# Transposing the first four MoBA heads' probabilities with VectorE blocks and a DRAM round trip, and moving both halves of the value product to one place

A Trainium2 kernel in raw Bass, reviewed for correctness before it was run.

## The reference

~~~python
import math
import jax, jax.numpy as jnp
from jax import lax
import numpy as np
D_MODEL = 1024
BATCH = 1
SEQ = 256
DEPTH = 1
RET_HEADS = 4
RET_QK_DIM = 64
RET_V_DIM = 128
RET_CHUNK = 128
RET_WIDTH = RET_HEADS * RET_V_DIM
MOBA_HEADS = 8
MOBA_HEAD_DIM = 64
MOBA_WIDTH = MOBA_HEADS * MOBA_HEAD_DIM
MOBA_BLOCK = 256
MOBA_TOPK = 3
MOBA_QBLOCK = 64
REL_BUCKETS = 32
REL_MAX_DIST = 128
D_FF = -(-8 * D_MODEL // (3 * 256)) * 256
MIX_WIDTH = RET_WIDTH + MOBA_WIDTH
IN_COLS = 2 * RET_HEADS * RET_QK_DIM + 2 * RET_WIDTH + 3 * MOBA_WIDTH
EPS = 1e-6
ROPE_BASE = 10000.0
kernel_name = "hybrid_retention_moba_sandwich_block"
def rmsnorm(x, g):
    xf = x.astype(jnp.float32)
    y = xf * lax.rsqrt(jnp.mean(xf * xf, axis=-1, keepdims=True) + EPS)
    return (y * g.astype(jnp.float32)).astype(x.dtype)
def head_rmsnorm(x):
    xf = x.astype(jnp.float32)
    return (xf * lax.rsqrt(jnp.mean(xf * xf, axis=-1, keepdims=True) + EPS)).astype(x.dtype)
def rotary(x):
    s, d = x.shape[1], x.shape[-1]
    half = d // 2
    inv_freq = ROPE_BASE ** (-jnp.arange(half, dtype=jnp.float32) / half)
    ang = jnp.arange(s, dtype=jnp.float32)[:, None] * inv_freq[None, :]
    cos = jnp.cos(ang)[None, :, None, :]
    sin = jnp.sin(ang)[None, :, None, :]
    xf = x.astype(jnp.float32)
    x1, x2 = xf[..., :half], xf[..., half:]
    return jnp.concatenate([x1 * cos - x2 * sin, x2 * cos + x1 * sin], axis=-1).astype(x.dtype)
def t5_bucket(rel):
    n = jnp.maximum(rel, 0)
    max_exact = REL_BUCKETS // 2
    is_small = n < max_exact
    nf = jnp.maximum(n, 1).astype(jnp.float32)
    large = max_exact + (jnp.log(nf / max_exact) / math.log(REL_MAX_DIST / max_exact)
                         * (REL_BUCKETS - max_exact)).astype(jnp.int32)
    large = jnp.minimum(large, REL_BUCKETS - 1)
    return jnp.where(is_small, n, large)
def retention(q, k, v):
    b, s, h, dk = q.shape
    dv = v.shape[-1]
    c = RET_CHUNK
    n = s // c
    def to_chunks(t):
        return t.astype(jnp.float32).reshape(b, n, c, h, t.shape[-1]).transpose(1, 0, 3, 2, 4)
    qc, kc, vc = to_chunks(q), to_chunks(k), to_chunks(v)
    log_gamma = jnp.log1p(-jnp.exp(jnp.linspace(math.log(1.0 / 32), math.log(1.0 / 512), RET_HEADS)))
    log_gamma = log_gamma.astype(jnp.float32)
    idx = jnp.arange(c, dtype=jnp.float32)
    diff = idx[:, None] - idx[None, :]
    intra_decay = jnp.where(diff >= 0, jnp.exp(jnp.maximum(diff, 0.0)[None] * log_gamma[:, None, None]), 0.0)
    q_decay = jnp.exp((idx + 1.0)[None, :] * log_gamma[:, None])
    k_decay = jnp.exp((c - 1.0 - idx)[None, :] * log_gamma[:, None])
    chunk_decay = jnp.exp(c * log_gamma)
    def step(state, inp):
        qi, ki, vi = inp
        scores = jnp.einsum('bhid,bhjd->bhij', qi, ki) * intra_decay[None]
        o = jnp.einsum('bhij,bhje->bhie', scores, vi)
        o = o + jnp.einsum('bhid,bhde->bhie', qi * q_decay[None, :, :, None], state)
        new_state = state * chunk_decay[None, :, None, None] + jnp.einsum(
            'bhjd,bhje->bhde', ki * k_decay[None, :, :, None], vi)
        return new_state, o
    state0 = jnp.zeros((b, h, dk, dv), jnp.float32)
    _, o = lax.scan(step, state0, (qc, kc, vc))
    return o.transpose(1, 0, 3, 2, 4).reshape(b, s, h, dv).astype(v.dtype)
def moba_attention(q, k, v, rel_bias):
    b, s, h, d = q.shape
    bs = MOBA_BLOCK
    nb = -(-s // bs)
    sp = nb * bs
    pad = sp - s
    def prep(t):
        return jnp.pad(t, ((0, 0), (0, pad), (0, 0), (0, 0))).transpose(0, 2, 1, 3)
    q, k, v = prep(q), prep(k), prep(v)
    kb = k.reshape(b, h, nb, bs, d)
    vb = v.reshape(b, h, nb, bs, d)
    k_mean = jnp.mean(kb.astype(jnp.float32), axis=3)
    gate = jnp.einsum('bhsd,bhnd->bhsn', q.astype(jnp.float32), k_mean)
    q_blk = jnp.arange(sp) // bs
    fully_past = jnp.arange(nb)[None, :] < q_blk[:, None]
    gate = jnp.where(fully_past[None, None], gate, -jnp.inf)
    topk = min(MOBA_TOPK, nb)
    vals, sel = lax.top_k(gate, topk)
    valid = jnp.isfinite(vals)
    sel = jnp.where(valid, sel, 0)
    bias_t = rel_bias.T.astype(jnp.float32)
    scale = d ** -0.5
    bi = jnp.arange(b)[:, None, None, None]
    hi = jnp.arange(h)[None, :, None, None]
    kidx = jnp.arange(bs)
    def query_block(start):
        qs = lax.dynamic_slice_in_dim(q, start, MOBA_QBLOCK, axis=2)
        sel_b = lax.dynamic_slice_in_dim(sel, start, MOBA_QBLOCK, axis=2)
        valid_b = lax.dynamic_slice_in_dim(valid, start, MOBA_QBLOCK, axis=2)
        qp = start + jnp.arange(MOBA_QBLOCK)
        k_sel = kb[bi, hi, sel_b]
        v_sel = vb[bi, hi, sel_b]
        s_sel = jnp.einsum('bhqd,bhqnkd->bhqnk', qs, k_sel).astype(jnp.float32) * scale
        kp_sel = sel_b[..., None] * bs + kidx
        bias_sel = bias_t[hi[..., None], t5_bucket(qp[None, None, :, None, None] - kp_sel)]
        s_sel = jnp.where(valid_b[..., None], s_sel + bias_sel, -jnp.inf)
        own = start // bs
        k_own = lax.dynamic_index_in_dim(kb, own, axis=2, keepdims=False)
        v_own = lax.dynamic_index_in_dim(vb, own, axis=2, keepdims=False)
        s_own = jnp.einsum('bhqd,bhkd->bhqk', qs, k_own).astype(jnp.float32) * scale
        rel_own = qp[:, None] - (own * bs + kidx)[None, :]
        bias_own = bias_t[:, t5_bucket(rel_own)]
        s_own = jnp.where(rel_own[None, None] >= 0, s_own + bias_own[None], -jnp.inf)
        logits = jnp.concatenate([s_sel.reshape(b, h, MOBA_QBLOCK, topk * bs), s_own], axis=-1)
        p = jax.nn.softmax(logits, axis=-1).astype(v.dtype)
        p_sel = p[..., :topk * bs].reshape(b, h, MOBA_QBLOCK, topk, bs)
        p_own = p[..., topk * bs:]
        return (jnp.einsum('bhqnk,bhqnkd->bhqd', p_sel, v_sel)
                + jnp.einsum('bhqk,bhkd->bhqd', p_own, v_own))
    starts = jnp.arange(sp // MOBA_QBLOCK) * MOBA_QBLOCK
    o = lax.map(query_block, starts)
    o = o.transpose(1, 2, 0, 3, 4).reshape(b, h, sp, d)[:, :, :s]
    return o.transpose(0, 2, 1, 3)
def setup_inputs(seed: int = 0) -> dict:
    key = jax.random.key(seed)
    ks = jax.random.split(key, 12)
    f32 = jnp.float32
    def w(k, shape, fan_in):
        return jax.random.normal(k, shape, f32) * fan_in ** -0.5
    def gain(k):
        return 1.0 + 0.02 * jax.random.normal(k, (DEPTH, D_MODEL), f32)
    return {
        "x": jax.random.normal(ks[0], (BATCH, SEQ, D_MODEL), f32),
        "w_in": w(ks[1], (DEPTH, D_MODEL, IN_COLS), D_MODEL),
        "w_out": w(ks[2], (DEPTH, MIX_WIDTH, D_MODEL), MIX_WIDTH),
        "pre_mix_norm": gain(ks[3]),
        "post_mix_norm": gain(ks[4]),
        "pre_ffn_norm": gain(ks[5]),
        "post_ffn_norm": gain(ks[6]),
        "rel_bias": 0.5 * jax.random.normal(ks[7], (REL_BUCKETS, MOBA_HEADS), f32),
        "w_gate": w(ks[8], (DEPTH, D_MODEL, D_FF), D_MODEL),
        "w_up": w(ks[9], (DEPTH, D_MODEL, D_FF), D_MODEL),
        "w_down": w(ks[10], (DEPTH, D_FF, D_MODEL), D_FF),
    }
def reference(x, w_in, w_out, pre_mix_norm, post_mix_norm, pre_ffn_norm, post_ffn_norm,
              rel_bias, w_gate, w_up, w_down):
    b, s, _ = x.shape
    sizes = [RET_HEADS * RET_QK_DIM, RET_HEADS * RET_QK_DIM, RET_WIDTH, RET_WIDTH,
             MOBA_WIDTH, MOBA_WIDTH, MOBA_WIDTH]
    split_at = np.cumsum(sizes)[:-1].tolist()
    for layer in range(DEPTH):
        h = rmsnorm(x, pre_mix_norm[layer])
        proj = h @ w_in[layer]
        rq, rk, rv, rg, mq, mk, mv = jnp.split(proj, split_at, axis=-1)
        rq = rotary(rq.reshape(b, s, RET_HEADS, RET_QK_DIM))
        rk = rotary(rk.reshape(b, s, RET_HEADS, RET_QK_DIM)) * (RET_QK_DIM ** -0.5)
        rv = rv.reshape(b, s, RET_HEADS, RET_V_DIM)
        ret = head_rmsnorm(retention(rq, rk, rv)).reshape(b, s, RET_WIDTH)
        ret = jax.nn.silu(rg) * ret
        moba = moba_attention(mq.reshape(b, s, MOBA_HEADS, MOBA_HEAD_DIM),
                              mk.reshape(b, s, MOBA_HEADS, MOBA_HEAD_DIM),
                              mv.reshape(b, s, MOBA_HEADS, MOBA_HEAD_DIM),
                              rel_bias).reshape(b, s, MOBA_WIDTH)
        mix = jnp.concatenate([ret, moba], axis=-1) @ w_out[layer]
        x = x + rmsnorm(mix, post_mix_norm[layer])
        h = rmsnorm(x, pre_ffn_norm[layer])
        f = (jax.nn.silu(h @ w_gate[layer]) * (h @ w_up[layer])) @ w_down[layer]
        x = x + rmsnorm(f, post_ffn_norm[layer])
    return x
_drawn_inputs = setup_inputs
def setup_inputs(seed=0):
    import zlib
    import numpy as np
    out = dict(_drawn_inputs(seed))
    spreads = {}
    factors = {'post_mix_norm': 3.484, 'pre_ffn_norm': 3.235, 'post_ffn_norm': 4.753}
    for name, (base, spread) in spreads.items():
        noise = np.random.default_rng([zlib.crc32(name.encode()), seed]).standard_normal(out[name].shape)
        drawn = base * np.exp(spread * noise) if base else spread * noise
        out[name] = __import__('jax').numpy.asarray(drawn.astype(out[name].dtype))
    for name, factor in factors.items():
        out[name] = (out[name] * factor).astype(out[name].dtype)
    return out
~~~

## The kernel before

This version passed the check below.

Parts that the change does not touch are left out, as marked.

~~~python
import math
from contextlib import ExitStack
import numpy as np
import concourse.bass as bass
from concourse import mybir
F32 = mybir.dt.float32
F32R = mybir.dt.float32r
BF16 = mybir.dt.bfloat16
ALU = mybir.AluOpType
ACT = mybir.ActivationFunctionType
AX_X = mybir.AxisListType.X
P = 128
D = 1024
S = 256
NT = S // P
NK = D // P
RH, RD, RV = 4, 64, 128
MH, MD = 8, 64
MB = MH * MD // P
IN_COLS = 2 * RH * RD + 2 * RH * RV + 3 * MH * MD
DFF = -(-8 * D // (3 * 256)) * 256
EPS = 1e-6
BUCKETS, MAX_DIST = 32, 128
CW = 512
UNIT = 1024
RQK_COL, RV_COL, RG_COL, MQ_COL, MK_COL, MV_COL = range(6)
ORDER = [MQ_COL, MK_COL, MV_COL, RQK_COL, RV_COL, RG_COL]
NG = IN_COLS // CW
UPG = NK * CW // UNIT
KPU = UNIT // CW
N_IN = NG * UPG
WOUT_K = [4, 5, 6, 7, 0, 1, 2, 3]
N_OUT = len(WOUT_K)
FG = 256
NF = DFF // FG
GU = NK * 2 * FG // UNIT
DN = FG * D // (P * UNIT)
PER = GU + DN
RAW = 6
RING = 8
DRING = 4
HALVED = 4
WARM = 10
LEAD = 4
LO_UNITS = {15: [], 16: [], 17: [], 18: [19, 20], 19: [21, 22], 20: [23, 24]}
HI_UNITS = {19: [], 20: [23, 24]}
MASKED = 1e30
B, Q = 32, 4
REV = 2 * P + S // 2
QK_T, S0, RQK_T = 9, 10, 18
RS_U = 20
RPV_SLOT = {21: [0, 1], 22: [2, 3]}
FOURS = [10, 14]
FOURS_T = [13, 18]
FOURS_PV = [14, 20]
EVAC = [15, 21]
EVAC_LO = [17, 21]
XG_U = 22
def backwards(ap):
    *outer, (step, n) = [list(d) for d in ap.ap]
    return bass.AP(ap.tensor, ap.offset + (n - 1) * step, [*outer, [-step, n]])
def hybrid_layer(nc, xt, x, g_post_mix, g_pre_ffn, g_post_ffn, rel_bias,
                 w_in, w_out, w_gu, w_dn, ident_c, rope_c, decay_c, bucket_c, bias_row, h_rows, out):
    with ExitStack() as ctx:
        def sb(name, shape, dt=F32, scope=ctx):
            return scope.enter_context(nc.sbuf_tensor(name, shape, dt))
        def sem(name):
            return ctx.enter_context(nc.semaphore(name))
        raw = sb("raw", [P, RAW, UNIT])
        w_hi = sb("w_hi", [P, RING, UNIT], F32R)
        w_lo = sb("w_lo", [P, RING, UNIT], F32R)
        a_hi = sb("a_hi", [P, NK, S], F32R)
# ... lines 73 to 90 left out
        RET_ = 4
        FACTORS = [(what, t) for what in (X_, RET_, MIX_, X1_, F_) for t in range(NT)]
        with ExitStack() as attn:
            rv = sb("rv", [P, NT, CW], scope=attn)
            decay = sb("decay", [P, RH, 3 * P], scope=attn)
            rope = sb("rope", [P, NT, 3, RD // 2], scope=attn)
            lmin = sb("lmin", [P, NT, MH], scope=attn)
            esum = sb("esum", [P, NT, MH], scope=attn)
            erec = sb("erec", [P, NT, MH], scope=attn)
            rms4 = sb("rms4", [P, NT, RH], scope=attn)
            rs4 = sb("rs4", [P, NT, RH], scope=attn)
            with ExitStack() as early:
                qn = sb("qn", [P, NT, CW], scope=early)
                kn = sb("kn", [P, NT, CW], scope=early)
                xT = sb("xT", [P, NK + NK * S], scope=early)
                rel = sb("rel", [BUCKETS + 1, MH], scope=early)
                bucket = sb("bucket", [BUCKETS + 1, REV], scope=early)
                brow = sb("brow", [MH, REV], scope=early)
            with ExitStack() as late:
                rot = sb("rot", [P, NT, CW], scope=late)
                rqk = sb("rqk", [P, RH + RH // 2, S], scope=late)
                rs = sb("rs", [P, RH, 3 * P], scope=late)
                with ExitStack() as mid:
                    bias = sb("bias", [P, MH, S], scope=mid)
                    qT = sb("qT", [P, MB, S], scope=mid)
                    kT = sb("kT", [P, MB, S], scope=mid)
                    pr = sb("pr", [P, 4, 3 * P], scope=mid)
                    pT = sb("pT", [P, 4, 3 * P], scope=mid)
                with ExitStack() as tail:
                    ret = sb("ret", [P, NT, CW], scope=tail)
                    gate = sb("gate", [P, NT, CW], scope=tail)
                    mix = sb("mix", [P, NT, D], scope=tail)
        with ExitStack() as ffn:
            d_hi = sb("d_hi", [P, DRING, UNIT], F32R, scope=ffn)
            d_lo = sb("d_lo", [P, DRING, UNIT], F32R, scope=ffn)
            h_hi = sb("h_hi", [P, NT, DN, P], F32R, scope=ffn)
            h_lo = sb("h_lo", [P, NT, DN, P], F32R, scope=ffn)
            sil = sb("sil", [P, NT, FG], scope=ffn)
# ... lines 129 to 133 left out
        bank01 = ctx.enter_context(nc.psum_tensor("bank01", [P, 2, CW], F32))
        bank23 = ctx.enter_context(nc.psum_tensor("bank23", [P, 2, CW], F32))
        bank45 = ctx.enter_context(nc.psum_tensor("bank45", [P, 2, CW], F32))
        bank67 = ctx.enter_context(nc.psum_tensor("bank67", [P, 2, CW], F32))
        pj = [bank01, bank23]
        wk = bank45
        po = bank67
        ro = bank01
        pm = [bank67, bank23]
        ph = bank45
        def pg(g0):
            return bank45 if g0 % 2 else bank01
        pt = {0: bank01, NF - 1: bank45}
        pf = [bank67, bank23]
# ... lines 148 to 181 left out
        k_nat = sem("k_nat")
        v_nat = sem("v_nat")
        pn_ready = sem("pn_ready")
        ahead_hi = sem("ahead_hi")
        ahead_lo = sem("ahead_lo")
        rv_nat = sem("rv_nat")
        rot_ready = sem("rot_ready")
        gate_ready = sem("gate_ready")
        q_turned = sem("q_turned")
        k_turned = sem("k_turned")
        r_turned = sem("r_turned")
        qT_ready = sem("qT_ready")
        kT_ready = sem("kT_ready")
        qT_odd = sem("qT_odd")
        kT_odd = sem("kT_odd")
        rT_ready = sem("rT_ready")
        s_done = sem("s_done")
        l_ready = sem("l_ready")
        p_ready = sem("p_ready")
        pt_done = sem("pt_done")
        pT_ready = sem("pT_ready")
        pv_done = sem("pv_done")
        rs_done = sem("rs_done")
        rs_ready = sem("rs_ready")
        ro_done = sem("ro_done")
        sq4_done = sem("sq4_done")
        ret_ready = sem("ret_ready")
        mix_ready = sem("mix_ready")
        mix_turned = sem("mix_turned")
# ... lines 211 to 235 left out
        def gu_n(g, s):
            return N_IN + N_OUT + GU + PER * (g - 1) + s
        def dn_n(g, j):
            if isinstance(g, int) and g == NF - 1:
                return N_IN + N_OUT + GU + PER * g + j
            return N_IN + N_OUT + GU + PER * g + GU + j
        assert PER == RAW
        def score_bank(h):
            n, j = divmod(h, 4)
            return (pj[1 - n] if j < 2 else wk)[:, j % 2, :]
        H = P // 2
        def from_half(banks, half):
            return banks[:, half, :].rearrange("p (t b i) -> p t b i", b=MB, i=H)
        def by_half(dst, half):
            return dst[:, :, :].rearrange("p b (t f i) -> p t b f i", f=2, i=H)[:, :, :, half, :]
        def turned_halves(h):
            banks = wk if h % 4 < 2 else po
            return banks[:, :, h % 2 * 3 * H:(h % 2 + 1) * 3 * H].rearrange("p f (n i) -> p n f i", i=H)
        def retention_bank(h):
            return [wk[:, 0, :], wk[:, 1, :], po[:, 0, :], ro[:, 0, :]][h]
        def po_heads(j):
            return po[:, j, :].rearrange("p (n i) -> p n i", i=P)
        def turned_heads(m, j):
            return m[:, 4 + 2 * j:6 + 2 * j, :].rearrange("p b (t i) -> p (b t) i", i=P)
        def gain(k):
            return xT[:, k:k + 1]
        def x_block(k):
            return xT[:, NK + k * S:NK + (k + 1) * S]
        def wait_x_block(eng, k):
            if k == 0:
# ... lines 266 to 270 left out
        def wait_factor(eng, what, t):
            eng.wait_ge(rstd_ready, FACTORS.index((what, t)) + 1)
        def wait_projection(eng, group, t):
            if t == 0:
# ... lines 275 to 294 left out
        def _(sp):
            def load(n, slot, src):
                if not (isinstance(n, int) and n < RAW):
                    sp.wait_ge(lo_ready, n - RAW + 1)
                sp.dma_start(raw[:, slot, :], src).then_inc(raw_loaded[slot], 16)
            def load_x(k0, k1, done):
                a, b = (NK + k0 * S if k0 else 0), NK + k1 * S
                sp.dma_start(xT[:, a:b], xt[:, a:b]).then_inc(done, 16)
            for n in range(N_IN):
                if 5 <= n < 5 + NT:
                    sp.dma_start(xs[:, n - 5, :], x[(n - 5) * P:(n - 4) * P, :]).then_inc(x_loaded[n - 5], 16)
                if n == 6:
                    sp.dma_start(ident[:, :], ident_c).then_inc(ident_loaded, 16)
                if n < HALVED:
                    for i in range(KPU):
                        sp.dma_start(raw[:, n, i * CW:(i + 1) * CW], w_in[n][:, i * CW:(i + 1) * CW]
                                     ).then_inc(raw_half[n] if i == 0 else raw_loaded[n], 16)
                        if n == 0:
                            load_x(i, i + 1, xt_first if i == 0 else xt_loaded[0])
                        elif i == 0:
                            load_x(KPU * n, KPU * (n + 1), xt_loaded[n])
                elif n < NK // KPU:
                    load_x(KPU * n, KPU * (n + 1), xt_loaded[n])
                    load(n, n % RAW, w_in[n])
                else:
                    load(n, n % RAW, w_in[n])
                if n == 12:
                    sp.dma_start(rope[:, :, :, :], rope_c).then_inc(rope_loaded, 16)
                if n == 15:
                    sp.dma_start(decay[:, :, :], decay_c).then_inc(decay_loaded, 16)
                if n == 16:
                    sp.dma_start(gp[:, :], g_pre_ffn.broadcast_to([P, D])).then_inc(gp_loaded, 16)
                if n == 18:
                    sp.dma_start(gm[:, :], g_post_mix.broadcast_to([P, D])).then_inc(gm_loaded, 16)
            for i in range(N_OUT):
                load(N_IN + i, (N_IN + i) % RAW, w_out[i])
            base = N_IN + N_OUT
            for s in range(GU):
                load(base + s, (base + s) % RAW, w_gu[s])
            def store_squares(g):
                sp.wait_ge(sq_ready, NT * g)
                sp.dma_start(h_rows, hid_sq[:, :, :, :].rearrange("p q t c -> p q (t c)")).then_inc(sq_stored, 16)
            def load_turned(g):
                sp.wait_ge(sq_stored, 16 * g)
                row = NT * DN * B
                for q in range(Q):
                    sp.dma_start(hid_T[q * B:(q + 1) * B, :, :, :].rearrange("p q n i -> p q (n i)"),
                                 bass.AP(h_rows.tensor, q * row, [[Q * row, B], [B * Q * row, Q], [1, row]])
                                 ).then_inc(hT_loaded, 16)
            def group(g, n0):
                for s in range(GU):
                    load(gu_n(g, s), (n0 + s) % RAW, w_gu[GU * g + s])
                if not (isinstance(g, int) and g <= 2):
                    store_squares(g - 2)
                for j in range(DN):
                    load(dn_n(g - 1, j), (n0 + GU + j) % RAW, w_dn[DN * (g - 1) + j])
                if not (isinstance(g, int) and g <= 2):
                    load_turned(g - 2)
            group(1, gu_n(1, 0))
            group(2, gu_n(2, 0))
            sp.wait_ge(gu_done, 1)
            sp.dma_start(gf[:, :], g_post_ffn.broadcast_to([P, D])).then_inc(gf_loaded, 16)
            with sp.Fori(3, NF - 1, 2) as g:
                group(g, gu_n(3, 0))
                group(g + 1, gu_n(4, 0))
            store_squares(NF - 2)
            for j in range(DN):
                load(dn_n(NF - 1, j), dn_n(NF - 1, j) % RAW, w_dn[DN * (NF - 1) + j])
            load_turned(NF - 2)
            for t in range(NT):
                for c in range(2):
                    sp.wait_ge(res_ready, 2 * t + c + 1)
                    sp.dma_start(out[t * P:(t + 1) * P, c * CW:(c + 1) * CW],
                                 res[:, t, c * CW:(c + 1) * CW]).then_inc(out_stored, 16)
            sp.wait_ge(out_stored, 16 * 2 * NT)
        @block.gpsimd
        def _(pool):
# ... lines 372 to 381 left out
            pool.wait_ge(brow_ready, 1)
            pool.dma_start(bias_row, brow[:, :]).then_inc(brow_stored, 16)
            for i in range(NT):
                factor(i)
            pool.wait_ge(brow_stored, 16)
            pool.wait_ge(x_lo, NK)
            pool.dma_start(bias[:, :, :], bass.AP(bias_row.tensor, 0, [[1, P], [REV, MH], [1, S]])
                           ).then_inc(bias_loaded, 16)
            for what in (RET_, MIX_):
                for t in range(NT):
                    factor(FACTORS.index((what, t)))
            for c in range(2):
                cols = slice(c * CW, (c + 1) * CW)
# ... lines 395 to 397 left out
            for t in range(NT):
                factor(FACTORS.index((X1_, t)))
            for t in range(NT):
                factor(FACTORS.index((F_, t)))
        @block.scalar
        def _(act):
# ... lines 404 to 409 left out
            def squares(what, t, c, src):
# ... lines 411 to 413 left out
                act.activation(junk[:, 0:CW], src, ACT.Square, scale=1.0 / math.sqrt(D),
                               accum_out=ms[:, what, t, c:c + 1]).then_inc(sq_done, 1)
            act.dma_start(bucket[:, :], bucket_c).then_inc(rel_loaded, 16)
            act.dma_start(rel[0:BUCKETS, :], rel_bias).then_inc(rel_loaded, 16)
            act.wait_ge(half_ready, 1)
# ... lines 419 to 430 left out
                    act.activation(a_hi[:, k, :], x_block(k), ACT.Copy, scale=gain(k)).then_inc(x_hi, 1)
            def rows_out(dst, group, scale, done):
                for t in range(NT):
                    wait_projection(act, group, t)
                    act.activation(dst[:, t, :], pj[group % 2][:, t, :], ACT.Copy,
                                   scale=scale(t)).then_inc(done, 1)
            def r_x(t):
                return rstd[:, X_, t:t + 1]
            for u in range(N_IN):
                if u in EVAC:
                    j = EVAC.index(u)
                    act.wait_ge(pv_done, 4 * j + 4)
                    act.activation(turned_heads(m_hi, j), backwards(po_heads(j)), ACT.Copy
                                   ).then_inc(ahead_hi, 1)
                for h in range(u - 1 - S0, u + 3 - S0) if u - 1 in FOURS else ():
                    act.wait_ge(l_ready, h + 1)
                    for t, (a, b) in enumerate([(0, P), (P, 3 * P)]):
                        act.activation(pr[:, h % 4, a:b], pr[:, h % 4, a:b], ACT.Exp,
                                       bias=lmin[:, t, h:h + 1], scale=-1.0,
                                       accum_out=esum[:, t, h:h + 1]).then_inc(p_ready, 1)
                if u == QK_T + 1:
                    act.wait_ge(q_turned, 1)
                    act.activation(by_half(qT, 1), backwards(from_half(wk, 0)), ACT.Copy).then_inc(qT_ready, 1)
                    act.wait_ge(k_turned, 1)
                    act.activation(by_half(kT, 0), from_half(po, 0), ACT.Copy).then_inc(kT_ready, 1)
                if u == RQK_T + 1:
                    act.wait_ge(r_turned, 1)
                    for f in range(2):
                        act.activation(rqk[:, 0:RH, :].rearrange("p b (t f i) -> p t b f i", f=2, i=H)[:, :, :, f, :],
                                       bank23[:, f, :].rearrange("p (t b i) -> p t b i", b=RH, i=H), ACT.Copy
                                       ).then_inc(rT_ready, 1)
                if u - 1 in FOURS_T:
                    n = FOURS_T.index(u - 1)
                    for h in range(4 * n, 4 * n + 4):
                        act.wait_ge(pt_done, h // 2 * 2 + 2)
                        if n == 1:
                            act.wait_ge(pv_done, 4)
                        act.activation(pT[:, h % 4, :].rearrange("p (n f i) -> p n f i", f=2, i=H),
                                       turned_halves(h), ACT.Copy).then_inc(pT_ready, 1)
                if u == UPG:
                    act.wait_ge(nq_ready, 1)
                    wait_factor(act, X_, NT - 1)
                    rows_out(qn, 0, lambda t: nq[:, t:t + 1], q_nat)
                if u == 2 * UPG:
                    rows_out(kn, 1, r_x, k_nat)
                if u == 3 * UPG:
                    rows_out(v, 2, r_x, v_nat)
                if u == 5 * UPG:
                    rows_out(rv, 4, r_x, rv_nat)
                for n in HI_UNITS.get(u, [u + LEAD]):
                    hi_in(n)
                if u == 0:
                    act.wait_ge(brow_done, 1)
                    act.activation(brow[:, :], wk[0:MH, 0, 0:REV], ACT.Copy).then_inc(brow_ready, 1)
                if u < NT:
                    act.wait_ge(w_used, 1)
# ... lines 487 to 489 left out
                if u == XG_U + 1:
                    act.wait_ge(ro_done, RH)
                    for t in range(NT):
                        act.activation(ret[:, t, :], ro[:, t, :], ACT.Square, scale=1.0 / math.sqrt(RV)
                                       ).then_inc(sq4_done, 1)
            for t in range(NT):
                wait_projection(act, NG - 1, t)
                act.activation(gate[:, t, :], pj[1][:, t, :], ACT.Silu, scale=r_x(t)).then_inc(gate_ready, 1)
            for n in range(N_IN + LEAD, N_IN + N_OUT):
                hi_in(n)
            for t, b in ((0, 1), (1, 0)):
                act.wait_ge(mix_turned, t + 1)
                act.activation(m_hi[:, 0:4, t * P:(t + 1) * P],
                               wk[:, b, :].rearrange("p (b i) -> p b i", i=P), ACT.Copy
                               ).then_inc(mhi_ready, 1)
            for s in range(GU):
# ... lines 506 to 598 left out
        def _(dve):
# ... lines 600 to 624 left out
            def rotary(t):
# ... lines 626 to 630 left out
                def table(i, n):
                    return rope[:, t, i:i + 1, :].broadcast_to([P, n, half])
                wait_projection(dve, 3, t)
                dve.scalar_tensor_tensor(out=rot[:, t, :].rearrange("p (n d) -> p n d", d=half), in0=src,
# ... lines 635 to 637 left out
                small(dve.scalar_tensor_tensor(out=turned[:, :, 1, :], in0=halves[:, :, 0, :], scalar=r,
                                               in1=table(1, 2 * RH), op0=ALU.mult, op1=ALU.mult))
                dve.tensor_tensor(rot[:, t, :], rot[:, t, :], rot_b[:, :], ALU.add).then_inc(rot_ready, 1)
                dve.wait_ge(rot_ready, t + 1)
            def ahead_low(j):
                dve.wait_ge(ahead_hi, j + 1)
                dve.tensor_tensor(turned_heads(m_lo, j), backwards(po_heads(j)),
                                  turned_heads(m_hi, j).bitcast(F32), ALU.subtract
                                  ).then_inc(ahead_lo, 1)
            def logits(h):
                dve.wait_ge(s_done, h + 1)
                if h >= 4:
                    dve.wait_ge(pt_done, h - 3)
                for t, (a, b) in enumerate([(0, P), (P, 3 * P)]):
                    ins = dve.tensor_tensor_reduce(out=pr[:, h % 4, a:b], in0=score_bank(h)[:, a:b],
                                                   in1=bias[:, h, P - t * P:S], scale=1.0,
                                                   scalar=3.0e38, op0=ALU.add, op1=ALU.min,
                                                   accum_out=lmin[:, t, h:h + 1])
                ins.then_inc(l_ready, 1)
            for u in range(N_IN):
                if u == QK_T:
                    dve.wait_ge(q_turned, 1)
                    dve.tensor_copy(by_half(qT, 0), backwards(from_half(wk, 1))).then_inc(qT_odd, 1)
                    dve.wait_ge(k_turned, 1)
                    dve.tensor_copy(by_half(kT, 1), from_half(po, 1)).then_inc(kT_odd, 1)
                if u - 1 in FOURS:
                    if u == S0 + 1:
# ... lines 665 to 669 left out
                for h in scaled_heads:
                    dve.wait_ge(p_ready, NT * (h + 1))
                    small(dve.reciprocal(erec[:, :, h:h + 1], esum[:, :, h:h + 1]))
                    for t, (a, b) in enumerate([(0, P), (P, 3 * P)]):
                        dve.tensor_scalar(pr[:, h % 4, a:b], pr[:, h % 4, a:b], erec[:, t, h:h + 1], None,
                                          ALU.mult).then_inc(pn_ready, 1)
                if u == 4 * UPG:
                    dve.wait_ge(rope_loaded, 16)
                    rotary(0)
                if u == 4 * UPG + 1:
                    rotary(1)
                if u == EVAC_LO[0]:
                    ahead_low(0)
                if u <= RS_U:
                    for n in LO_UNITS.get(u, [u + LEAD]):
                        lo_in(n)
                if u < NT:
                    factor(X_, u, 2 * u + 2)
                if u == NT:
                    wait_factor(dve, X_, NT - 1)
                    dve.tensor_scalar(nq[:, :], rstd[:, X_, :], -1.0 / math.sqrt(MD), None, ALU.mult
                                      ).then_inc(nq_ready, 1)
                for h in range(RH) if u == RS_U + 1 else ():
                    if h == 0:
                        dve.wait_ge(decay_loaded, 16)
                    dve.wait_ge(rs_done, h + 1)
                    dve.tensor_tensor(rs[:, h, :], retention_bank(h)[:, 0:3 * P], decay[:, h, :],
                                      ALU.mult).then_inc(rs_ready, 1)
                if u > RS_U:
                    lo_in(u + LEAD)
                if u == EVAC_LO[1]:
                    ahead_low(1)
                if u == XG_U:
                    dve.wait_ge(gp_loaded, 16)
                    dve.wait_ge(pv_done, MH)
                    for t in range(NT):
                        dve.wait_ge(x_loaded[t], 16)
                        dve.tensor_tensor(xg[:, t, :], xs[:, t, :], gp[:, :], ALU.mult
                                          ).then_inc(xg_ready, 1)
                if u == XG_U + 1:
                    for t in range(NT):
# ... lines 711 to 716 left out
                    for t in range(NT):
                        wait_factor(dve, RET_, t)
                        dve.tensor_tensor(ret[:, t, :].rearrange("p (h e) -> p h e", e=RV),
                                          ro[:, t, :].rearrange("p (h e) -> p h e", e=RV),
                                          rs4[:, t, :].unsqueeze(2).broadcast_to([P, RH, RV]),
                                          ALU.mult).then_inc(ret_ready, 1)
            for t in range(NT):
                dve.wait_ge(gate_ready, t + 1)
                dve.wait_ge(ret_ready, t + 1)
                dve.tensor_tensor(mix[:, t, 0:CW], ret[:, t, :], gate[:, t, :], ALU.mult
                                  ).then_inc(mix_ready, 1)
            for n in range(N_IN + LEAD, N_IN + N_OUT):
                lo_in(n)
            dve.wait_ge(gm_loaded, 16)
            dve.wait_ge(xg_ready, NT)
            dve.tensor_tensor(gp[:, :], gm[:, :], gp[:, :], ALU.mult).then_inc(xg_ready, 1)
            for t, b in ((0, 1), (1, 0)):
                dve.wait_ge(mhi_ready, t + 1)
                dve.tensor_tensor(m_lo[:, 0:4, t * P:(t + 1) * P],
                                  wk[:, b, :].rearrange("p (b i) -> p b i", i=P),
                                  m_hi[:, 0:4, t * P:(t + 1) * P].bitcast(F32), ALU.subtract
                                  ).then_inc(mlo_ready, 1)
# ... lines 739 to 874 left out
        def _(pe):
# ... lines 876 to 890 left out
            def turn_all(banks, src, done):
# ... lines 892 to 895 left out
                ins.then_inc(done, 1)
            ones = nc.const_aps.tensor(1.0, (P, CW), BF16)
            for _ in range(WARM):
                pe.matmul(bank67[:, 0, :], ones[:, 0:P], ones, start=True, stop=True)
            def bias_row_product():
                pe.wait_ge(rel_one, 1)
                pe.wait_ge(rel_loaded, 32)
                pe.matmul(wk[0:MH, 0, 0:REV], rel[:, :], bucket[:, :], start=True, stop=True
                          ).then_inc(brow_done, 1)
            def first_unit(u):
# ... lines 906 to 925 left out
            for u in range(N_IN):
# ... lines 927 to 931 left out
                for t in range(0 if u < HALVED else NT):
                    if s == 0:
                        if g == 2:
                            pe.wait_ge(q_nat, t + 1)
                        if g == 3:
                            pe.wait_ge(l_ready, 2)
                        if g == 4:
                            pe.wait_ge(l_ready, 6)
                        if g == 5:
                            pe.wait_ge(rT_ready, NT)
# ... lines 942 to 953 left out
                if u == QK_T:
                    pe.wait_ge(ident_loaded, 16)
                    pe.wait_ge(brow_ready, 1)
                    pe.wait_ge(q_nat, NT)
                    turn_all(wk, qn, q_turned)
                    pe.wait_ge(k_nat, NT)
                    turn_all(po, kn, k_turned)
                if u in FOURS:
                    n = FOURS.index(u)
                    pe.wait_ge(qT_ready, 1)
                    pe.wait_ge(qT_odd, 1)
                    pe.wait_ge(kT_ready, 1)
                    pe.wait_ge(kT_odd, 1)
                    if n == 1:
                        pe.wait_ge(pT_ready, 4)
                    for b in (2 * n, 2 * n + 1):
                        for t, keys in enumerate([slice(0, P), slice(0, S)]):
                            cols = slice(t * P, (2 * t + 1) * P)
                            for odd in range(2):
                                rows = slice(64 * odd, 64 * odd + 64)
                                ins = pe.matmul(score_bank(2 * b + odd)[:, cols], qT[rows, b, tile(t)],
                                                kT[rows, b, keys], start=True, stop=True)
                                if t == 1:
                                    ins.then_inc(s_done, 1)
                if u in FOURS_T:
                    n = FOURS_T.index(u)
                    pe.wait_ge(l_ready, 4 * n + 4)
                    for h in range(4 * n, 4 * n + 4):
                        if h == 6:
                            pe.wait_ge(ahead_lo, 1)
                        pe.wait_ge(pn_ready, NT * (h + 1))
                        for i in range(3):
                            ins = turn_halves(turned_halves(h)[:, i, :, :], pr[:, h % 4, i * P:(i + 1) * P])
                        ins.then_inc(pt_done, 1)
                if u == RQK_T:
                    for t in range(NT):
                        pe.wait_ge(rot_ready, t + 1)
                        for b in range(RH):
                            ins = turn_halves(bank23[:, :, (t * RH + b) * H:(t * RH + b + 1) * H],
                                              rot[:, t, b * P:(b + 1) * P])
                    ins.then_inc(r_turned, 1)
                if u == RS_U:
                    pe.wait_ge(rT_ready, NT)
                    pe.wait_ge(pT_ready, MH)
                    pe.wait_ge(ahead_lo, 1)
                    pe.wait_ge(rv_nat, NT)
                    for b in range(RH // 2):
                        for t, toks in enumerate([slice(0, S), slice(P, S)]):
                            for odd in range(2):
                                rows = slice(64 * odd, 64 * odd + 64)
                                ins = pe.matmul(retention_bank(2 * b + odd)[:, 2 * t * P:(2 + t) * P],
                                                rqk[rows, RH // 2 + b, tile(t)], rqk[rows, b, toks],
                                                start=True, stop=True)
                                if t == 1:
                                    ins.then_inc(rs_done, 1)
                if u in FOURS_PV:
                    n = FOURS_PV.index(u)
                    if n == 0:
                        pe.wait_ge(v_nat, NT)
                    pe.wait_ge(pT_ready, 4 * n + 4)
                    for b in (2 * n, 2 * n + 1):
                        for t in range(NT):
                            for odd in range(2):
                                rows = slice(64 * odd, 64 * odd + 64)
                                h = 2 * b + odd
                                ins = pe.matmul(po[rows, n, b % 2 * S + t * P:(b % 2 + 1) * S],
                                                v[:, t, h * MD:(h + 1) * MD], pT[:, h % 4, 2 * t * P:(t + 2) * P],
                                                start=(t == 0), stop=(t == 1))
                                if t == 1:
                                    ins.then_inc(pv_done, 1)
                for h in RPV_SLOT.get(u, []):
                    cols = slice(h * RV, (h + 1) * RV)
                    pe.wait_ge(rs_ready, RH)
                    pe.matmul(ro[:, 0, cols], rs[:, h, 0:P], rv[:, 0, cols], start=True, stop=True)
                    pe.matmul(ro[:, 1, cols], rs[:, h, P:2 * P], rv[:, 0, cols], start=True, stop=False)
                    pe.matmul(ro[:, 1, cols], rs[:, h, 2 * P:3 * P], rv[:, 1, cols],
                              start=False, stop=True).then_inc(ro_done, 1)
            def mixer(t, part, c, between=None):
                for i in range(4 * part, 4 * part + 4):
# ... lines 1033 to 1041 left out
                    if between and i == 4 * part + 1:
                        between()
                return ins
            for t, b in ((0, 1), (1, 0)):
                if t == 0:
                    pe.wait_ge(ahead_lo, 2)
                else:
                    pe.wait_ge(gate_ready, NT)
                for c in range(2):
                    mixer(t, 0, c)
                pe.wait_ge(mix_ready, t + 1)
                turn(wk[:, b, :], mix[:, t, 0:CW], 4, mix_turned)
            pe.wait_ge(mlo_ready, 1)
            for c in range(2):
# ... lines 1056 to 1131 left out
def _bucket(n):
    exact = BUCKETS // 2
    far = exact + (np.log(np.maximum(n, 1).astype(np.float32) / np.float32(exact))
                   / np.float32(math.log(MAX_DIST / exact)) * np.float32(BUCKETS - exact)).astype(np.int32)
    return np.where(n < exact, n, np.minimum(far, BUCKETS - 1))
def _constants():
    ident = np.eye(P, dtype=np.float32)
# ... lines 1139 to 1152 left out
    bucket[BUCKETS, ~past] = MASKED
    return {"ident_c": ident, "rope_c": rope, "decay_c": decay, "bucket_c": bucket}
def _laid_out(i):
    def a(name):
        return np.asarray(i[name])
    x = a("x")[0]
    w_in = a("w_in")[0].reshape(UPG, KPU, P, NG, CW)[:, :, :, ORDER]
    gate = a("w_gate")[0].reshape(GU, KPU, P, NF, FG)
    up = a("w_up")[0].reshape(GU, KPU, P, NF, FG)
    w_down = a("w_down")[0]
    in_squares = w_down[FG:FG * (NF - 1)].reshape(NF - 2, Q, DN, B, D).transpose(0, 2, 1, 3, 4)
    return {
        "xt": np.concatenate([a("pre_mix_norm")[0].reshape(NK, P).T,
                              x.T.reshape(NK, P, S).transpose(1, 0, 2).reshape(P, NK * S)], 1),
# ... lines 1167 to 1170 left out
        "rel_bias": a("rel_bias"),
        "w_in": w_in.transpose(3, 0, 2, 1, 4).reshape(N_IN, P, UNIT),
        "w_out": a("w_out")[0].reshape(NK, P, D)[WOUT_K],
        "w_gu": np.stack([gate, up], 4).transpose(3, 0, 2, 1, 4, 5).reshape(NF * GU, P, UNIT),
        "w_dn": np.concatenate([w_down[:FG].reshape(DN, P, D), in_squares.reshape(DN * (NF - 2), P, D),
                                w_down[FG * (NF - 1):].reshape(DN, P, D)]),
    }
def kernel(**inputs):
    import concourse.bacc as bacc
    from concourse.bass_utils import run_bass_kernel_spmd
    arrays = {k: np.ascontiguousarray(v) for k, v in {**_laid_out(inputs), **_constants()}.items()}
    nc = bacc.Bacc("TRN2", target_bir_lowering=False, num_devices=1)
    args = {k: nc.dram_tensor(f"in_{k}", v.shape, mybir.dt.from_np(v.dtype), kind="ExternalInput").ap()
            for k, v in arrays.items()}
    args["bias_row"] = nc.dram_tensor("bias_row", (MH, REV), F32, kind="Internal").ap()
    args["h_rows"] = nc.dram_tensor("h_rows", (P, Q, NT * DN * B), F32, kind="Internal").ap()
    args["out"] = nc.dram_tensor("out", (S, D), F32, kind="ExternalOutput").ap()
    hybrid_layer(nc, **args)
    r = run_bass_kernel_spmd(nc, [{f"in_{k}": v for k, v in arrays.items()}], core_ids=[0])
    return r.results[0]["out"].reshape(1, S, D)
~~~

## The change

The change takes the transposes of heads 0 to 3 off TensorE. VectorE transposes each head's probabilities in 32x32 blocks into `pr_sq`, a view over the idle `pT`; one DMA stores them to `p_rows`, and four DMAs read them back with the blocks rearranged into `pT_first`. Heads 4 to 7 keep the TensorE transpose into `pT`. All eight value products then run at unit 20, both evacuations now run at unit 21, and the retention scores move off `po` so that it is free for the value product.

~~~diff
--- before.py
+++ after.py
@@ -50,18 +50,16 @@
 QK_T, S0, RQK_T = 9, 10, 18
 RS_U = 20
 RPV_SLOT = {21: [0, 1], 22: [2, 3]}
 FOURS = [10, 14]
-FOURS_T = [13, 18]
-FOURS_PV = [14, 20]
-EVAC = [15, 21]
-EVAC_LO = [17, 21]
+SQ_T, FOURS_T = 13, 18
+EVAC_U = 21
 XG_U = 22
 def backwards(ap):
     *outer, (step, n) = [list(d) for d in ap.ap]
     return bass.AP(ap.tensor, ap.offset + (n - 1) * step, [*outer, [-step, n]])
 def hybrid_layer(nc, xt, x, g_post_mix, g_pre_ffn, g_post_ffn, rel_bias,
-                 w_in, w_out, w_gu, w_dn, ident_c, rope_c, decay_c, bucket_c, bias_row, h_rows, out):
+                 w_in, w_out, w_gu, w_dn, ident_c, rope_c, decay_c, bucket_c, bias_row, h_rows, p_rows, out):
     with ExitStack() as ctx:
         def sb(name, shape, dt=F32, scope=ctx):
             return scope.enter_context(nc.sbuf_tensor(name, shape, dt))
         def sem(name):
@@ -115,8 +113,9 @@
                     qT = sb("qT", [P, MB, S], scope=mid)
                     kT = sb("kT", [P, MB, S], scope=mid)
                     pr = sb("pr", [P, 4, 3 * P], scope=mid)
                     pT = sb("pT", [P, 4, 3 * P], scope=mid)
+                    pT_first = sb("pT_first", [P, Q, 4, 3, B], scope=mid)
                 with ExitStack() as tail:
                     ret = sb("ret", [P, NT, CW], scope=tail)
                     gate = sb("gate", [P, NT, CW], scope=tail)
                     mix = sb("mix", [P, NT, D], scope=tail)
@@ -197,8 +196,11 @@
         rT_ready = sem("rT_ready")
         s_done = sem("s_done")
         l_ready = sem("l_ready")
         p_ready = sem("p_ready")
+        pr_sq_ready = sem("pr_sq_ready")
+        pr_sq_stored = sem("pr_sq_stored")
+        pT_loaded = sem("pT_loaded")
         pt_done = sem("pt_done")
         pT_ready = sem("pT_ready")
         pv_done = sem("pv_done")
         rs_done = sem("rs_done")
@@ -247,13 +249,18 @@
         def from_half(banks, half):
             return banks[:, half, :].rearrange("p (t b i) -> p t b i", b=MB, i=H)
         def by_half(dst, half):
             return dst[:, :, :].rearrange("p b (t f i) -> p t b f i", f=2, i=H)[:, :, :, half, :]
+        pr_sq = pT[:, :, :].rearrange("p h c -> p (h c)").rearrange("p (q h i c) -> p q h i c", q=Q, h=4, i=3)
+        def probabilities(h, t):
+            if h < 4:
+                return pT_first[:, :, h, 2 * t:2 + t, :].rearrange("p q i c -> p i q c")
+            return pT[:, h % 4, 2 * t * P:(t + 2) * P]
         def turned_halves(h):
             banks = wk if h % 4 < 2 else po
             return banks[:, :, h % 2 * 3 * H:(h % 2 + 1) * 3 * H].rearrange("p f (n i) -> p n f i", i=H)
         def retention_bank(h):
-            return [wk[:, 0, :], wk[:, 1, :], po[:, 0, :], ro[:, 0, :]][h]
+            return [wk[:, 0, :], wk[:, 1, :], ro[:, 0, :], ro[:, 1, :]][h]
         def po_heads(j):
             return po[:, j, :].rearrange("p (n i) -> p n i", i=P)
         def turned_heads(m, j):
             return m[:, 4 + 2 * j:6 + 2 * j, :].rearrange("p b (t i) -> p (b t) i", i=P)
@@ -317,8 +324,18 @@
                     load_x(KPU * n, KPU * (n + 1), xt_loaded[n])
                     load(n, n % RAW, w_in[n])
                 else:
                     load(n, n % RAW, w_in[n])
+                if n == SQ_T + LEAD + 4:
+                    sp.wait_ge(pr_sq_ready, 4)
+                    sp.dma_start(p_rows, pr_sq.rearrange("p q h i c -> p q (h i c)")).then_inc(pr_sq_stored, 16)
+                if n == SQ_T + LEAD + 6:
+                    sp.wait_ge(pr_sq_stored, 16)
+                    row = 4 * 3 * B
+                    for q in range(Q):
+                        sp.dma_start(pT_first[q * B:(q + 1) * B].rearrange("p q h i c -> p q (h i c)"),
+                                     bass.AP(p_rows.tensor, q * row, [[Q * row, B], [B * Q * row, Q], [1, row]])
+                                     ).then_inc(pT_loaded, 16)
                 if n == 12:
                     sp.dma_start(rope[:, :, :, :], rope_c).then_inc(rope_loaded, 16)
                 if n == 15:
                     sp.dma_start(decay[:, :, :], decay_c).then_inc(decay_loaded, 16)
@@ -436,10 +453,9 @@
                                    scale=scale(t)).then_inc(done, 1)
             def r_x(t):
                 return rstd[:, X_, t:t + 1]
             for u in range(N_IN):
-                if u in EVAC:
-                    j = EVAC.index(u)
+                for j in range(2) if u == EVAC_U else ():
                     act.wait_ge(pv_done, 4 * j + 4)
                     act.activation(turned_heads(m_hi, j), backwards(po_heads(j)), ACT.Copy
                                    ).then_inc(ahead_hi, 1)
                 for h in range(u - 1 - S0, u + 3 - S0) if u - 1 in FOURS else ():
@@ -458,14 +474,12 @@
                     for f in range(2):
                         act.activation(rqk[:, 0:RH, :].rearrange("p b (t f i) -> p t b f i", f=2, i=H)[:, :, :, f, :],
                                        bank23[:, f, :].rearrange("p (t b i) -> p t b i", b=RH, i=H), ACT.Copy
                                        ).then_inc(rT_ready, 1)
-                if u - 1 in FOURS_T:
-                    n = FOURS_T.index(u - 1)
-                    for h in range(4 * n, 4 * n + 4):
-                        act.wait_ge(pt_done, h // 2 * 2 + 2)
-                        if n == 1:
-                            act.wait_ge(pv_done, 4)
+                if u - 1 == FOURS_T:
+                    act.wait_ge(pr_sq_stored, 16)
+                    for h in range(4, MH):
+                        act.wait_ge(pt_done, h // 2 * 2 - 2)
                         act.activation(pT[:, h % 4, :].rearrange("p (n f i) -> p n f i", f=2, i=H),
                                        turned_halves(h), ACT.Copy).then_inc(pT_ready, 1)
                 if u == UPG:
                     act.wait_ge(nq_ready, 1)
@@ -646,9 +660,9 @@
                                   ).then_inc(ahead_lo, 1)
             def logits(h):
                 dve.wait_ge(s_done, h + 1)
                 if h >= 4:
-                    dve.wait_ge(pt_done, h - 3)
+                    dve.wait_ge(pr_sq_ready, h - 3)
                 for t, (a, b) in enumerate([(0, P), (P, 3 * P)]):
                     ins = dve.tensor_tensor_reduce(out=pr[:, h % 4, a:b], in0=score_bank(h)[:, a:b],
                                                    in1=bias[:, h, P - t * P:S], scale=1.0,
                                                    scalar=3.0e38, op0=ALU.add, op1=ALU.min,
@@ -677,10 +691,12 @@
                     dve.wait_ge(rope_loaded, 16)
                     rotary(0)
                 if u == 4 * UPG + 1:
                     rotary(1)
-                if u == EVAC_LO[0]:
-                    ahead_low(0)
+                for h in range(4) if u == SQ_T else ():
+                    dve.wait_ge(pn_ready, NT * (h + 1))
+                    dve.transpose(pr_sq[:, :, h, :, :].rearrange("p q i c -> p i q c"),
+                                  pr[:, h, :].rearrange("p (i q c) -> p i q c", i=3, q=Q)).then_inc(pr_sq_ready, 1)
                 if u <= RS_U:
                     for n in LO_UNITS.get(u, [u + LEAD]):
                         lo_in(n)
                 if u < NT:
@@ -696,10 +712,10 @@
                     dve.tensor_tensor(rs[:, h, :], retention_bank(h)[:, 0:3 * P], decay[:, h, :],
                                       ALU.mult).then_inc(rs_ready, 1)
                 if u > RS_U:
                     lo_in(u + LEAD)
-                if u == EVAC_LO[1]:
-                    ahead_low(1)
+                for j in range(2) if u == EVAC_U else ():
+                    ahead_low(j)
                 if u == XG_U:
                     dve.wait_ge(gp_loaded, 16)
                     dve.wait_ge(pv_done, MH)
                     for t in range(NT):
@@ -964,9 +980,10 @@
                     pe.wait_ge(qT_odd, 1)
                     pe.wait_ge(kT_ready, 1)
                     pe.wait_ge(kT_odd, 1)
                     if n == 1:
-                        pe.wait_ge(pT_ready, 4)
+                        pe.wait_ge(l_ready, 4)
+                        pe.wait_ge(v_nat, NT)
                     for b in (2 * n, 2 * n + 1):
                         for t, keys in enumerate([slice(0, P), slice(0, S)]):
                             cols = slice(t * P, (2 * t + 1) * P)
                             for odd in range(2):
@@ -974,29 +991,25 @@
                                 ins = pe.matmul(score_bank(2 * b + odd)[:, cols], qT[rows, b, tile(t)],
                                                 kT[rows, b, keys], start=True, stop=True)
                                 if t == 1:
                                     ins.then_inc(s_done, 1)
-                if u in FOURS_T:
-                    n = FOURS_T.index(u)
-                    pe.wait_ge(l_ready, 4 * n + 4)
-                    for h in range(4 * n, 4 * n + 4):
-                        if h == 6:
-                            pe.wait_ge(ahead_lo, 1)
+                if u == FOURS_T:
+                    pe.wait_ge(l_ready, MH)
+                    for h in range(4, MH):
                         pe.wait_ge(pn_ready, NT * (h + 1))
                         for i in range(3):
                             ins = turn_halves(turned_halves(h)[:, i, :, :], pr[:, h % 4, i * P:(i + 1) * P])
                         ins.then_inc(pt_done, 1)
                 if u == RQK_T:
+                    pe.wait_ge(rot_ready, NT)
                     for t in range(NT):
-                        pe.wait_ge(rot_ready, t + 1)
                         for b in range(RH):
                             ins = turn_halves(bank23[:, :, (t * RH + b) * H:(t * RH + b + 1) * H],
                                               rot[:, t, b * P:(b + 1) * P])
                     ins.then_inc(r_turned, 1)
                 if u == RS_U:
                     pe.wait_ge(rT_ready, NT)
-                    pe.wait_ge(pT_ready, MH)
-                    pe.wait_ge(ahead_lo, 1)
+                    pe.wait_ge(pT_ready, 4)
                     pe.wait_ge(rv_nat, NT)
                     for b in range(RH // 2):
                         for t, toks in enumerate([slice(0, S), slice(P, S)]):
                             for odd in range(2):
@@ -1005,20 +1018,18 @@
                                                 rqk[rows, RH // 2 + b, tile(t)], rqk[rows, b, toks],
                                                 start=True, stop=True)
                                 if t == 1:
                                     ins.then_inc(rs_done, 1)
-                if u in FOURS_PV:
-                    n = FOURS_PV.index(u)
-                    if n == 0:
-                        pe.wait_ge(v_nat, NT)
-                    pe.wait_ge(pT_ready, 4 * n + 4)
-                    for b in (2 * n, 2 * n + 1):
+                if u == RS_U:
+                    pe.wait_ge(v_nat, NT)
+                    pe.wait_ge(pT_loaded, 16 * Q)
+                    for b in range(MB):
                         for t in range(NT):
                             for odd in range(2):
                                 rows = slice(64 * odd, 64 * odd + 64)
                                 h = 2 * b + odd
-                                ins = pe.matmul(po[rows, n, b % 2 * S + t * P:(b % 2 + 1) * S],
-                                                v[:, t, h * MD:(h + 1) * MD], pT[:, h % 4, 2 * t * P:(t + 2) * P],
+                                ins = pe.matmul(po[rows, b // 2, b % 2 * S + t * P:(b % 2 + 1) * S],
+                                                v[:, t, h * MD:(h + 1) * MD], probabilities(h, t),
                                                 start=(t == 0), stop=(t == 1))
                                 if t == 1:
                                     ins.then_inc(pv_done, 1)
                 for h in RPV_SLOT.get(u, []):
@@ -1183,8 +1194,9 @@
     args = {k: nc.dram_tensor(f"in_{k}", v.shape, mybir.dt.from_np(v.dtype), kind="ExternalInput").ap()
             for k, v in arrays.items()}
     args["bias_row"] = nc.dram_tensor("bias_row", (MH, REV), F32, kind="Internal").ap()
     args["h_rows"] = nc.dram_tensor("h_rows", (P, Q, NT * DN * B), F32, kind="Internal").ap()
+    args["p_rows"] = nc.dram_tensor("p_rows", (P, Q, 4 * 3 * B), F32, kind="Internal").ap()
     args["out"] = nc.dram_tensor("out", (S, D), F32, kind="ExternalOutput").ap()
     hybrid_layer(nc, **args)
     r = run_bass_kernel_spmd(nc, [{f"in_{k}": v for k, v in arrays.items()}], core_ids=[0])
     return r.results[0]["out"].reshape(1, S, D)
~~~

## The check

The check is the build for the chip, then a run in the instruction-level simulator with its race detector on. The run must end, and the outputs must be finite and agree with the reference within bounds. The ways it can end:

A. it passes
B. a data race: two accesses to the same memory (SBUF, PSUM or DRAM) that nothing orders, a PSUM bank conflict among them
C. a semaphore race: a wait that different increments can meet, or an increment or clear that is not ordered with a wait and can change what the wait sees
D. deadlock or hang: instructions wait on each other for ever, whether the build finds the cycle, the simulator stops, or the run times out
E. NaN or inf turns up in an output or on the way
F. wrong values: finite, but they differ from the reference by more than the check allows
G. a read of memory that was never written or still holds another tile's data, or an access out of bounds
H. the build refuses the kernel: no space, an operand or instruction that the hardware rules do not allow, or a check of the builder such as low-precision accumulation
I. the chip stops the program with an error

## The review, before the run

**Layout.** This was worked out first, because a slip here gives finite wrong values.
- The block transpose gives `pr_sq[32a+c, q, h, i, r] = pr[32a+r, h, 128i+32q+c]`.
- The reload has source steps `[[Q*row, B], [B*Q*row, Q], [1, row]]` at offset `q*row`, with row 384. It puts p_rows partition 32a+k, block q, at `pT_first[32q+k, a, ...]`.
- Keys therefore lie on partitions, and queries run as (block, lane). `"p q i c -> p i q c"` restores query order 32q+c.
- The slice `2*t:2+t` gives i = 0,1 and then i = 2, so 256 and 128 columns, matching the `po` slices. The reversed query order passes through unchanged, as it did with the TensorE transpose.
- Four heads fill all 4·4·3·32 = 1536 elements of `pr_sq`, and four 32-partition loads fill `pT_first`. Nothing is read unwritten.

**`pr_sq` over `pT`.**
- VectorE writes it at unit 13, after `dve.wait_ge(pn_ready, NT * (h + 1))`.
- SP stores after `sp.wait_ge(pr_sq_ready, 4)` and reloads after `pr_sq_stored` reaches 16.
- ScalarE overwrites `pT` only after `act.wait_ge(pr_sq_stored, 16)`.
- `logits(h)` reuses `pr` only after `pr_sq_ready >= h-3`, and TensorE no longer reads `pr` for heads 0 to 3.

**Counts.**
- `pt_done` and `pT_ready` now total 4. ScalarE waits 2, 2, 4, 4 (`h // 2 * 2 - 2`), and TensorE waits for 4.
- `pT_loaded` totals 64, the amount waited for.
- `pv_done` still totals 8, waited for at 4 and 8.

**PSUM.**
- Heads 4 and 5 score into bank01, which held V; the new `v_nat` wait covers it. Heads 6 and 7 score into `wk`; `l_ready >= 4` covers it.
- At unit 18 `wk` is free by `l_ready >= MH`. `po` last held the K transposes, already covered by `kT_ready` and `kT_odd`.
- Losing the `ahead_lo` wait would have left bank23 writes unordered with `rotary(1)`. `pe.wait_ge(rot_ready, NT)` now comes first.
- Retention heads 2 and 3 go to the two `ro` banks. `rv_nat` covers the earlier projection and `rs_ready >= RH` the later reuse. Odd and even row tiles still hit different banks.
- The `po` evacuation of bank 0 starts at `pv_done >= 4`, when TensorE is only in bank 1.

**Deadlock.**
- SP stops at n = 21 for VectorE's unit 13. Units up to 17, `rope` and `decay` are already issued by then.
- The load at n = 23 needs `lo_ready >= 18`, which `lo_in(17)` in unit 13 supplies. TensorE needs `pT_loaded` only at unit 20.
- ScalarE at unit 19 waits `r_turned` and then `pt_done`. TensorE's unit 18 needs neither of ScalarE's copies.
- The transposes wait on VectorE's own `pn_ready`, so `scaled_heads` must cover heads 0 to 3 by unit 13. That definition is out of view. The old order (TensorE transposing at unit 13, VectorE waiting for it at unit 15) bounds it to unit 14 at the latest. One trip after the exponentials, unit 12, is the natural place.

**Other reuse.** `pT_first` is last in `mid`, so no address before it moves. It lies past the end of `early` and `tail`. Any FFN buffer over it is written after the value product: `gf` waits `gu_done`.

**Least trust: SBUF space.** `pT_first` adds 6 KiB per partition to the attention peak, making that scope about 61 KiB. The visible rings and activations (`raw` 24, `w_hi` and `w_lo` 64, `a_hi` 8, and their partners) plausibly bring the total close to the 208 KiB the Trainium skill's SBUF page gives as usable on trn2. The hidden allocations decide it. Reusing `pT` for `pr_sq` suggests the room was counted. Next come the four-dimensional operands of `dve.transpose` and of the matmul's moving side; their element counts agree.

**Numerics.** The new path only moves fp32 values.

A 0.69, B 0.06, C 0.02, D 0.04, E 0.01, F 0.04, G 0.01, H 0.12, I 0.01

Forecast: A

## The result

The version passed the check. It also gave the right result on a Trainium2 chip.

## An earlier try

An earlier version of this change failed with a data race:

~~~text
PsumBankConflict: PSUM bank conflict (core 0): PE WRITE(bank23) and the earlier DVE READ(bank23) both use PSUM bank 3, partitions 0-31, and nothing orders them: the earlier instruction is DVE instruction #103 and engine PE is only synchronized with DVE instructions through #100. Two engines may not access one 2048-byte PSUM bank within the same 32-partition quadrant at the same time, reads included and whether or not their bytes overlap (here partitions 0-127 on DVE and 0-127 on PE): the bank is one single-ported RAM per partition and the hardware does not arbitrate. On trn2 the NEFF runs to completion and NRT reports TRAINIUM_NC_ERROR_TYPE_PSUM_COLLISION (NRT_EXEC_COMPLETED_WITH_ERR, code 1004), a colliding read can return corrupted data and a colliding Activation or DVE write is mostly dropped; measured for every pairing of a PE write, an Activation read or write and a DVE read or write in one block, clean across quadrants and across banks. Order the two with a semaphore wait, or put them on different banks. (neuron-cc's scheduler fences such pairs, in a pass concourse does not run; Tile serializes the accesses to each PSUM bank.)
[cut]
~~~

From that version to this one:

~~~diff
--- before.py
+++ after.py
@@ -994,20 +994,20 @@
                                     ins.then_inc(s_done, 1)
                 if u == FOURS_T:
                     pe.wait_ge(l_ready, MH)
                     for h in range(4, MH):
                         pe.wait_ge(pn_ready, NT * (h + 1))
                         for i in range(3):
                             ins = turn_halves(turned_halves(h)[:, i, :, :], pr[:, h % 4, i * P:(i + 1) * P])
                         ins.then_inc(pt_done, 1)
                 if u == RQK_T:
+                    pe.wait_ge(rot_ready, NT)
                     for t in range(NT):
-                        pe.wait_ge(rot_ready, t + 1)
                         for b in range(RH):
                             ins = turn_halves(bank23[:, :, (t * RH + b) * H:(t * RH + b + 1) * H],
                                               rot[:, t, b * P:(b + 1) * P])
                     ins.then_inc(r_turned, 1)
                 if u == RS_U:
                     pe.wait_ge(rT_ready, NT)
                     pe.wait_ge(pT_ready, 4)
                     pe.wait_ge(rv_nat, NT)
                     for b in range(RH // 2):
~~~

## Why

**The `bank23` reuse at unit 18 is the one place that a run decides.** In the earlier try the TensorE loop under `if u == RQK_T:` waited `pe.wait_ge(rot_ready, t + 1)`. No wait made the first pass follow `rotary(1)`. Its output `bank23[:, :, (t * RH + b) * H:(t * RH + b + 1) * H]` spans both banks, while `rotary(1)` could still be reading the second token tile's projection from `bank23[:, 1, :]`.

The tool reported PE WRITE against DVE READ on bank 3, with TensorE synchronized only through DVE instruction #100 and the reader being #103. It does not name `rotary(1)`; the banks and the wait lead there.

The older kernel had the same `t + 1` wait, but was covered elsewhere. Earlier in TensorE's unit 18, `pe.wait_ge(ahead_lo, 1)` at head 6 waited for `ahead_low(0)`. VectorE issued that at unit 17, after `rotary(1)`, also at unit 17 (`4 * UPG + 1`, UPG 4). Moving the evacuation to unit 21 removed the cover. The passing version differs only in `pe.wait_ge(rot_ready, NT)` before the loop, in place of the wait inside it.

**Other waits that took over from removed ones.**
- The scores of heads 4 and 5 go to `bank01`, which held V. The old `pT_ready` wait came after ScalarE's V copy; now `pe.wait_ge(v_nat, NT)` orders them. Without it, no printed wait would (not run).
- The scores of heads 6 and 7 go to `wk`, where `pe.wait_ge(l_ready, 4)` shows that heads 2 and 3 have been read.
- The value product writes `po`, which held the transposes of heads 6 and 7. It has no `pT_ready` wait of its own. It relies on `pe.wait_ge(pT_ready, 4)` in the retention block just before it, also at `RS_U`. Moving the product to an earlier unit would lose that order (not run).
- Retention heads 2 and 3 now use both banks of `ro`. `pe.wait_ge(rv_nat, NT)` precedes the scores and `pe.wait_ge(rs_ready, RH)` precedes the reuse.
- The mixer reuses `po` behind `pe.wait_ge(ahead_lo, 2)`, which covers both evacuations.

**The DRAM round trip.** SP waits `pr_sq_ready` for 4, stores, waits `pr_sq_stored` for 16, then reloads. The Trainium skill's page "DMA: Bandwidth & Descriptors" says that sharing a queue does not order a reading DMA behind a writing one, so that second wait is needed. ScalarE overwrites `pT` only behind the same semaphore. Four reloads of 16 give the 64 in `pe.wait_ge(pT_loaded, 16 * Q)`.

The reload's trip cannot move later. IN_COLS is 3072, so NG is 6 and `N_IN` is 24. The reload stands at trip 13 + 4 + 6 = 23, the last of `range(N_IN)`. One more and it would never be issued, leaving TensorE waiting at unit 20 (not run).

**Layout.** The transposed block at partition 32a+c, block q, is reloaded to partition 32q+c, block a. That puts keys on partitions, and `"p q i c -> p i q c"` restores query order. A swap of the two block steps would give finite wrong values (not run). The check passed and the chip's result was right.

**What the evidence leaves open.** The build accepted the SBUF space and operands, but the margin is not shown. The unit at which VectorE scales heads 0 to 3 is in left-out lines; the run ending shows that it comes soon enough. Nothing tells whether the change is faster.

## On a chip

The simulator's race detector judges whether accesses are ordered; here a chip run also gave the right result, which closes the question for that run. By the tool message, a kernel in which an unordered pair like the earlier one did collide would run to completion on trn2 and report a PSUM collision, possibly with corrupted data. No chip run of that earlier version is shown.

## The review in hindsight

The forecast was right. The deciding step was "Losing the `ahead_lo` wait would have left bank23 writes unordered with `rotary(1)`. `pe.wait_ge(rot_ready, NT)` now comes first." The earlier try failed on a TensorE write and a VectorE read of `bank23`, which the banks and the changed wait trace to that pair, and the two versions differ only in that wait.

Three arguments were thinner than the rest. The bound on `scaled_heads` came out as "unit 14 at the latest", yet the transposes at unit 13 need it by unit 13; the gap was filled with "the natural place". On SBUF space, "suggests the room was counted" reads the design rather than a line, although the review marked it as the least trusted place and gave H a fair chance. The deadlock count also did not note that the reload sits on the last of the 24 trips of SP's `range(N_IN)` loop, where an offset one larger would have been silently skipped.

## What to carry to other kernels

When a wait is removed or moved, list every earlier access on the other engine that it covered by program order, not only the one it was named for. Here a wait on an evacuation also protected a later overwrite of `bank23`. When a loop waits for one tile per pass, check that each pass's writes stay within the bank that tile frees: the Trainium skill's page "PSUM — Partial Sum Buffer" makes the unit of conflict the bank and 32-partition quadrant, so disjoint columns do not help.
